# A change to a kernel

A Trainium2 kernel in Tile for eight cores. Each change is traced through the code before it is run; then its result is given, and at the end why.

## The inputs

From the reference program:

~~~python
D_MODEL = 1024
BATCH = 1
SEQ = 1024
DEPTH = 2
GRID_W = 64
CTX_LEN = 256
N_MIXERS = 2
HEAD_DIM = 64
N_HEADS = D_MODEL // HEAD_DIM
A_KV_HEADS = 4
A_GROUPS = N_HEADS // A_KV_HEADS
A_WINDOW = 128
A_BLOCK = 128
A_INNER = N_HEADS * HEAD_DIM
A_KV_DIM = A_KV_HEADS * HEAD_DIM
A_IN_DIM = 2 * A_INNER + 2 * A_KV_DIM
B_KH_MAX = 8
B_KW = 16
B_QW = 16
B_REG_W = 2 * B_KW
B_INNER = N_HEADS * HEAD_DIM
B_IN_DIM = 4 * B_INNER
ROPE_BASE = 10000.0
LN_EPS = 1e-5
NEG_INF = -1e30
DEEPNORM_ALPHA = (2.0 * DEPTH) ** 0.25
DEEPNORM_BETA = (8.0 * DEPTH) ** -0.25
N_LAYERS_A = (DEPTH + 1) // 2
N_LAYERS_B = DEPTH // 2
kernel_name = "hybrid_window_gqa_neighbourhood_diffusion_trunk"
_drawn_inputs = setup_float32
def setup_float32(seed: int = 0) -> dict:
    key = jax.random.key(0)
    ks = jax.random.split(key, 14)
    f32 = jnp.float32
    d = D_MODEL
    return {
        "x": jax.random.normal(ks[0], (BATCH, SEQ, d), f32),
        "c": jax.random.normal(ks[1], (BATCH, d), f32),
        "ctx": jax.random.normal(ks[2], (BATCH, CTX_LEN, d), f32),
        "c_ctx": jax.random.normal(ks[3], (d,), f32),
        "w_ada": jax.random.normal(ks[4], (DEPTH, d, 3 * d), f32) * d ** -0.5,
        "b_ada": 0.01 * jax.random.normal(ks[5], (DEPTH, 3 * d), f32),
        "ln_g": 1.0 + 0.05 * jax.random.normal(ks[6], (DEPTH, d), f32),
        "ln_b": 0.02 * jax.random.normal(ks[7], (DEPTH, d), f32),
        "a_w_in": jax.random.normal(ks[8], (N_LAYERS_A, d, A_IN_DIM), f32) * d ** -0.5,
        "a_w_out": jax.random.normal(ks[9], (N_LAYERS_A, A_INNER, d), f32) * (A_INNER ** -0.5 * DEEPNORM_BETA),
        "a_sink": 0.5 * jax.random.normal(ks[10], (N_LAYERS_A, N_HEADS), f32),
        "b_w_in": jax.random.normal(ks[11], (N_LAYERS_B, d, B_IN_DIM), f32) * d ** -0.5,
        "b_w_out": jax.random.normal(ks[12], (N_LAYERS_B, B_INNER, d), f32) * (B_INNER ** -0.5 * DEEPNORM_BETA),
        "b_rel_bias": 0.5 * jax.random.normal(ks[13], (N_LAYERS_B, N_HEADS, 2 * B_KH_MAX - 1, 2 * B_KW - 1), f32),
    }
def setup_float32(seed=0):
    import zlib
    import numpy as np
    out = dict(_drawn_inputs(seed))
    spreads = {}
    factors = {'b_ada': 8.0, 'a_sink': 34.269, 'b_rel_bias': 4.999, 'ctx': 2.826}
    for name, (base, spread) in spreads.items():
        noise = np.random.default_rng([zlib.crc32(name.encode()), seed]).standard_normal(out[name].shape)
        drawn = base * np.exp(spread * noise) if base else spread * noise
        out[name] = __import__('jax').numpy.asarray(drawn.astype(out[name].dtype))
    for name, factor in factors.items():
        out[name] = (out[name] * factor).astype(out[name].dtype)
    return out
def setup_inputs():
    return {k: jnp.asarray(v).astype(jnp.bfloat16) for k, v in setup_float32(0).items()}
~~~

## The kernel

This version passes the check below. Parts that the changes do not touch are left out, as marked.

~~~python
import math
import ml_dtypes
import numpy as np
import concourse.bass as bass
from concourse.libnrt import get_dma_mask_from_physical, logical_to_physical_core_id
from concourse.replica_groups import CoreAddress
from concourse import mybir
BF = mybir.dt.bfloat16
F32 = mybir.dt.float32
ACT = mybir.ActivationFunctionType
ALU = mybir.AluOpType
NPBF = ml_dtypes.bfloat16
GROUPS = [list(range(8))]
ALPHA = (2.0 * 2) ** 0.25
EPS = 1e-5
CORES = ("core_a", "core_b", "hbm")
CS = (0, 8, 24, 32)
TYPE = (0, 1, 1, 2)
OFF = (0, -8, -16)
NEG = -1e30
def input_shard_spec():
    return {
        "w_ada": (None, None, CORES),
        "b_ada": (None, CORES),
        "b_rel_bias": (None, CORES, None, None),
    }
def rope_tables():
    t = np.arange(1024)
    inv = 10000.0 ** (-np.arange(16) / 16.0)
    ang = np.zeros((64, 1024))
    for d in range(64):
        pos = (t // 64) if d < 32 else (t % 64)
        ang[d] = pos * inv[d % 16]
    ang = np.concatenate([ang, ang], 0)
    return np.cos(ang).astype(NPBF), np.sin(ang).astype(NPBF)
def rope_perm():
    m = np.zeros((128, 128), np.float32)
    for base in range(0, 128, 32):
        for i in range(16):
            m[base + 16 + i, base + i] = -1.0
            m[base + i, base + 16 + i] = 1.0
    return m.astype(NPBF)
def halo_masks():
    kl = np.arange(128)[:, None]
    ql = np.arange(128)[None, :]
    out = np.zeros((2, 128, 2, 128), np.float32)
    out[0, :, 0, :] = kl <= ql
    out[1, :, 1, :] = ql <= kl
    return out.astype(NPBF)
UNITS = ((0, 0, 8, 0, 0), (1, 0, 8, 1, 0), (3, 8, 8, 2, 0), (2, 8, 8, 3, 0), (2, 4, 4, 4, 0), (1, 8, 4, 4, 64))
def nb_masks():
    out = np.zeros((128, 3, 5, 128), np.float32)
    for t, n in ((0, 0), (1, 1), (2, 3)):
        for g, r0, nr, u, col0 in UNITS:
            for r in range(r0, r0 + nr):
                rs = min(max(r - 4, 0), 8)
                for qc in range(16):
                    c = 16 * n + qc
                    cq = min(max(c - 8, 0), 48)
                    for i in range(4):
                        kr = 4 * g + i
                        for kc in range(32):
                            keyc = CS[n] + kc
                            ok = rs <= kr < rs + 8 and cq <= keyc < cq + 16
                            out[i * 32 + kc, t, u, col0 + (r - r0) * 16 + qc] = 0.0 if ok else NEG
    return out.astype(NPBF)
def ap_of(t, off, dims):
    base = t[:] if not isinstance(t, bass.AP) else t
    return bass.AP(base.tensor, base.offset + off, [list(base.ap[0])] + [list(d) for d in dims])
def kernel(tc, ins, outs):
    nc = tc.nc
    PE, V, S, G = nc.tensor, nc.vector, nc.scalar, nc.gpsimd
    SY = nc.sync
    c_ident = nc.inline_tensor(np.eye(128, dtype=np.float32).astype(NPBF), name="c_ident")
    c_perm = nc.inline_tensor(rope_perm(), name="c_perm")
    cosn, sinn = rope_tables()
    c_cos = nc.inline_tensor(cosn, name="c_cos")
    c_sin = nc.inline_tensor(sinn, name="c_sin")
    c_mask = nc.inline_tensor(nb_masks().reshape(128, 1920), name="c_mask")
    c_halo = nc.inline_tensor(halo_masks().reshape(256, 256), name="c_halo")
    scr = nc.dram_tensor("scr_bias", (2, 640), BF)
    pid = SY.partition_id()
    kvh = pid // 2
    def ld(out, in_):
        return tc.keep_in_program_order(SY.dma_start(out=out, in_=in_))
    half = pid % 2
    with tc.sbuf_pool(name="sb", bufs=1) as sb, tc.psum_pool(name="ps", bufs=1) as ps:
        with tc.block(schedule_with_timeline_sim=True):
            def mm2(name="mm"):
                return ps.tile([128, 2, 512], F32, name=name, tag="mm", bufs=2)
            def pj(name="pj"):
                return ps.tile([128, 512], F32, name=name, tag="pj", bufs=3)
            def tp(name="tp"):
                return ps.tile([128, 1024], BF, name=name, tag="tp", bufs=1)
            cin = sb.tile([16, 128], BF, name="cin")
            ld(out=cin[0:8, :], in_=ins["c"][0, :].rearrange("(k p) -> k p", p=128))
            ld(out=cin[8:16, :], in_=ins["c_ctx"][:].rearrange("(k p) -> k p", p=128))
            ident = sb.tile([128, 128], BF, name="ident")
            ld(out=ident[:], in_=c_ident[:, :])
            wada = [sb.tile([128, 8, 384], BF, name=f"wada{i}", tag=f"wada{i}") for i in range(2)]
            ld(out=wada[0][:], in_=ins["w_ada"][0].rearrange("(k p) n -> p k n", p=128))
            oth = sb.tile([38, 128], BF, name="oth")
            ld(out=oth[0:6, :], in_=ins["b_ada"].rearrange("l (j p) -> (l j) p", p=128))
            xrt = sb.tile([128, 7, 1024], BF, name="xrt", tag="big1")
            wa = sb.tile([128, 8, 704], BF, name="wa", tag="wa")
            awin = ins["a_w_in"][0].rearrange("(k p) n -> p k n", p=128)
            def ldx(s, src):
                ld(out=xrt[:, s, :], in_=src)
            ld(out=wa[:, :, 0:64], in_=awin[:, :, bass.ds(kvh * 64 + 1024, 64)])
            for s in range(4):
                ldx(s, ins["x"][0, bass.ds(half * 512 + s * 128, 128), :])
            ct = sb.tile([16, 128], F32, name="ct")
            S.activation(ct[:], cin[:], ACT.Tanh, scale=0.5)
            csl = sb.tile([16, 128], BF, name="csl")
            V.scalar_tensor_tensor(csl[:], ct[:], 1.0, cin[:], ALU.add, ALU.mult)
            cp = tp("cp")
            PE.transpose(cp[:, 0:16], csl[:], ident[0:16, 0:16])
            cT = sb.tile([128, 2, 8], BF, name="cT")
            V.tensor_scalar(cT[:], cp[:, 0:16].rearrange("p (v k) -> p v k", v=2), 0.5, None, ALU.mult)
            cp2 = tp("cp2")
            PE.transpose(cp2[:, 0:6], oth[0:6, :], ident[0:6, 0:6])
            bada = sb.tile([128, 2, 3], F32, name="bada")
            V.tensor_copy(bada[:], cp2[:, 0:6].rearrange("p (l j) -> p l j", l=2))
            ma = [sb.tile([128, 8, 6], F32, name=f"ma{i}") for i in range(2)]
            ml = [sb.tile([128, 3, 2], F32, name=f"ml{i}") for i in range(2)]
            def ada(i):
                mp = pj("mp")
                for j in range(3):
                    for k in range(8):
                        PE.matmul(mp[:, 2 * j:2 * j + 2], wada[i][:, k, 128 * j:128 * j + 128], cT[:, :, k], start=(k == 0), stop=(k == 7))
                V.tensor_tensor(ml[i][:], mp[:, 0:6].rearrange("p (j v) -> p j v", j=3), bada[:, i, :].unsqueeze(2).to_broadcast([128, 3, 2]), ALU.add)
                with tc.collective(replica_groups=GROUPS, shared_outs=[ma[i][:]], sems=1) as cc:
                    inc = cc.remote_dma_broadcast_einops(ma[i][:], ml[i][:].rearrange("p j v -> p (j v)"), remote_sem=cc.sems[0], repeat="R p f -> S p R f")
                    cc.wait_inc(cc.sems[0], inc, acquire=[ma[i][:]])
                m = ma[i][:].rearrange("p r (j v) -> p (r j) v", v=2)
                return [m[:, 8 * j:8 * j + 8, :] for j in range(3)]
            shiftA, scaleA, gateA = ada(0)
            V.tensor_copy(wa[0:1, 0, 128:129], ml[0][0:1, 0, 0:1])
            ld(out=wa[:, :, 128:384], in_=awin[:, :, bass.ds(kvh * 256, 256)])
            perm = sb.tile([128, 128], BF, name="perm")
            ld(out=perm[:], in_=c_perm[:, :])
            cos = sb.tile([128, 640], BF, name="cos", tag="s_cos")
            sin = sb.tile([128, 640], BF, name="sin", tag="s_sin")
            for t_, c_ in ((cos, c_cos), (sin, c_sin)):
                ld(out=t_[:, 0:512], in_=c_[:, bass.ds(half * 512, 512)])
                ld(out=t_[:, 512:640], in_=c_[:, bass.ds(512 - half * 128, 128)])
            ldx(4, ins["ctx"][0, bass.ds(half * 128, 128), :])
            ldx(5, ins["ctx"][0, bass.ds(128 - half * 128, 128), :])
            ld(out=wada[1][:], in_=ins["w_ada"][1].rearrange("(k p) n -> p k n", p=128))
            ldx(6, ins["x"][0, bass.ds(512 - half * 128, 128), :])
            ld(out=wa[:, :, 640:704], in_=awin[:, :, bass.ds(kvh * 64 + 1280, 64)])
            ld(out=wa[:, :, 384:640], in_=awin[:, :, bass.ds(kvh * 256 + 1536, 256)])
            bz = sb.tile([2, 640], BF, name="bz")
            V.memset(bz[:], 0.0)
            ld(out=bz[:, 64:529], in_=ins["b_rel_bias"][0].rearrange("h a b -> h (a b)"))
            hm = sb.tile([128, 2, 128], BF, name="hm")
            ld(out=hm[:].rearrange("p a n -> p (a n)"), in_=c_halo[bass.ds(half * 128, 128), :])
            sink = sb.tile([128, 4], BF, name="sink")
            ld(out=sink[:], in_=ins["a_sink"][0:1, bass.ds(kvh * 4, 4)].to_broadcast([128, 4]))
            ld(out=oth[6:22, :], in_=ins["ln_g"].rearrange("l (k p) -> (l k) p", p=128))
            ld(out=oth[22:38, :], in_=ins["ln_b"].rearrange("l (k p) -> (l k) p", p=128))
            ld(out=scr[:, :], in_=bz[:])
            woa = sb.tile([128, 8, 1024], BF, name="woa", tag="woa")
            ld(out=woa[:], in_=ins["a_w_out"][0].rearrange("(k p) n -> p k n", p=128))
            def late_loads():
                mask = sb.tile([128, 3, 5, 128], BF, name="mask", tag="s_mask")
                V.tensor_scalar(mask[0:1, 0, 0, 0:1], ml[1][0:1, 0, 0:1], 0.0, None, ALU.mult)
                ld(out=mask[:], in_=c_mask[:, :].rearrange("p (t q n) -> p t q n", t=3, q=5))
                TT = sb.tile([128, 2, 376], BF, name="TT")
# ... lines 170 to 174 left out
                xo = sb.tile([128, 1024], BF, name="xo", tag="s_xo")
                ld(out=xo[0:64, :], in_=ins["x"][0, bass.ds(pid * 64, 64), :])
                ld(out=xo[64:128, :], in_=ins["x"][0, bass.ds(pid * 64 + 512, 64), :])
                co = sb.tile([32, 1024], BF, name="co")
                ld(out=co[0:16, :], in_=ins["ctx"][0, bass.ds(pid * 16, 16), :])
                ld(out=co[16:32, :], in_=ins["ctx"][0, bass.ds(pid * 16 + 128, 16), :])
                wb = sb.tile([128, 8, 512], BF, name="wb")
                bwin = ins["b_w_in"][0].rearrange("(k p) n -> p k n", p=128)
                for s in range(4):
                    ld(out=wb[:, :, s * 128:(s + 1) * 128], in_=bwin[:, :, bass.ds(pid * 128 + s * 1024, 128)])
                wob = sb.tile([128, 8, 1024], BF, name="wob")
                ld(out=wob[:], in_=ins["b_w_out"][0].rearrange("(k p) n -> p k n", p=128))
                return mask, TT, xo, co, wb, wob
            G.tensor_copy(wa[:, :, 64:128], wa[:, :, 0:64])
            xT = sb.tile([128, 8, 896], BF, name="xT", tag="big2")
            onep = sb.tile([128, 8, 2], F32, name="onep")
            shb = sb.tile([128, 8, 2], BF, name="shb")
            wv = [sb.tile([128, 8, 704], BF, name=f"wv{v}", tag=f"wv{v}") for v in range(2)]
            bq = sb.tile([128, 5, 2], F32, name="bq")
            bqs = sb.tile([128, 5, 2], F32, name="bqs")
            bv = sb.tile([128, 2, 64], F32, name="bv")
            qT = sb.tile([128, 2, 640], BF, name="qT", tag="s_qT")
            kT = sb.tile([128, 896], BF, name="kT", tag="s_kT")
            gs = sb.tile([128, 2, 640], BF, name="gs", tag="s_gs")
            va = sb.tile([128, 7, 65], BF, name="va")
            G.memset(va[:, :, 64:65], 1.0)
            qraw = sb.tile([128, 2, 512], BF, name="qraw", tag="s_qraw")
            kraw = sb.tile([128, 640], BF, name="kraw", tag="s_kraw")
            es = sb.tile([128, 4], F32, name="es")
            pcx = [sb.tile([128, 2, 2, 640], BF, name=f"pc{c}", tag=f"pc{c}") for c in range(2)]
            platt = sb.tile([128, 4, 2, 2, 384], BF, name="platt", tag="pl")
            plat = [platt[:, j] for j in range(4)]
            phl = sb.tile([128, 2, 2, 256], BF, name="phl")
            NX = 162
            oT = sb.tile([128, 8, NX], BF, name="oT", tag="s_oT")
            G.memset(oT[:, :, 160:162], 0.0)
            oTv = oT[:, :, 0:160].rearrange("p s (c n) -> p c s n", c=2)
            EB = sb.tile([128, 5, 2, 4, 128], BF, name="EB", tag="wv1")
            def warm(n, mov):
                w = mm2("warm")
                for _ in range(n):
                    PE.matmul(w[:, 0, :], ident[:], mov, start=True, stop=True)
            def xtr(b, eng, pool=None):
                t = tp("xt") if pool is None else ps.tile([128, 1024], BF, name="xt", tag="pj", bufs=3)
                for k in range(8):
                    PE.transpose(t[:, k * 128:(k + 1) * 128], xrt[:, b, k * 128:(k + 1) * 128], ident[:])
                def ev():
                    dst = xT[:, :, b * 128:(b + 1) * 128]
                    src = t[:].rearrange("p (k n) -> p k n", k=8)
                    if eng is S:
                        S.copy(dst, src)
                    else:
                        V.tensor_copy(dst, src)
                return ev
            def mod0(lo, hi, ks=8):
                for k in range(ks, 8):
                    S.activation(wv[0][:, k, lo:hi], wa[:, k, lo:hi], ACT.Copy, scale=onep[:, k, 0:1])
                for k in range(ks):
                    V.tensor_scalar(wv[0][:, k, lo:hi], wa[:, k, lo:hi], onep[:, k, 0:1], None, ALU.mult)
            def mod1(lo, hi):
                G.tensor_tensor(wv[1][:, :, lo:hi], wa[:, :, lo:hi], onep[:, :, 1:2].to_broadcast([128, 8, hi - lo]), ALU.mult)
            def bias(j0, j1):
                bp = pj("bp")
                for j in range(j0, j1):
                    for k in range(8):
                        PE.matmul(bp[:, 2 * j:2 * j + 2], wa[:, k, 128 * j:128 * j + 128], shb[:, k, :], start=(k == 0), stop=(k == 7))
                V.tensor_copy(bq[:, j0:j1, :], bp[:, 2 * j0:2 * j1].rearrange("p (j v) -> p j v", v=2))
                if j0 > 0:
                    V.tensor_scalar(bqs[:, j0:j1, :], bq[:, j0:j1, :], 0.125 if j0 == 1 else 0.5, None, ALU.mult)
            def bias_v():
                bvp = pj("bvp")
                for v in range(2):
                    for k in range(8):
                        PE.matmul(bvp[:, v * 64:v * 64 + 64], shb[:, k, v:v + 1].to_broadcast([128, 128]), wa[:, k, 640:704], start=(k == 0), stop=(k == 7))
                V.tensor_copy(bv[:], bvp[:, 0:128].rearrange("p (v n) -> p v n", v=2))
            def proj(j, o, n, v):
                p = pj()
                for k in range(8):
                    PE.matmul(p[:, 0:n], wv[v][:, k, 128 * j:128 * j + 128], xT[:, k, o:o + n], start=(k == 0), stop=(k == 7))
                return p
            def rope_mm(raw, n):
                rp = pj("rp")
                PE.matmul(rp[:, 0:n], perm[:], raw, start=True, stop=True)
                return rp
            def rope_dve(dst, raw, rp, co_, n):
                t2 = sb.tile([128, 512], BF, name="t2", tag="t2", bufs=2)
                V.tensor_tensor(t2[:, 0:n], raw, cos[:, co_:co_ + n], ALU.mult)
                t1 = sb.tile([128, 512], BF, name="t1", tag="t1", bufs=2)
                V.tensor_tensor(t1[:, 0:n], rp[:, 0:n], sin[:, co_:co_ + n], ALU.mult)
                V.tensor_tensor(dst, t1[:, 0:n], t2[:, 0:n], ALU.add)
            def vproj(s0, ns, v):
                vp = pj("vp")
                for b in range(ns):
                    for k in range(8):
                        PE.matmul(vp[:, b * 64:b * 64 + 64], xT[:, k, (s0 + b) * 128:(s0 + b + 1) * 128], wv[v][:, k, 640:704], start=(k == 0), stop=(k == 7))
                V.tensor_tensor(va[:, s0:s0 + ns, 0:64], vp[:, 0:ns * 64].rearrange("p (b n) -> p b n", b=ns),
                                bv[:, v:v + 1, :].to_broadcast([128, ns, 64]), ALU.add)
            def qctx(c):
                p = proj(1 + c, 512, 128, 1)
                S.activation(qT[:, c, 512:640], p[:, 0:128], ACT.Identity, bias=bqs[:, 1 + c, 1:2], scale=0.125)
            def gproj(o, n, v, c, later=False):
                p = proj(3 + c, o, n, v)
                th = sb.tile([128, 512], BF, name="th", tag="th", bufs=2)
                hb = sb.tile([128, 512], BF, name="hb", tag="hb", bufs=2)
                S.activation(th[:, 0:n], p[:, 0:n], ACT.Tanh, bias=bqs[:, 3 + c, v:v + 1], scale=0.5)
                V.tensor_scalar(hb[:, 0:n], p[:, 0:n], bq[:, 3 + c, v:v + 1], 0.5, ALU.add, ALU.mult)
                fin = lambda: V.scalar_tensor_tensor(gs[:, c, o:o + n], th[:, 0:n], 1.0, hb[:, 0:n], ALU.add, ALU.mult)
                if later:
                    return fin
                fin()
            def sc(m, col, j, c, q0, n):
                for r in range(2):
                    PE.matmul(m[:, r, col:col + n], kT[64 * r:64 * r + 64, j * 128:j * 128 + 128], qT[64 * r:64 * r + 64, c, q0:q0 + n], start=True, stop=True)
            def sel(ap, upper):
                st = 1 if upper else -1
                G.affine_select(out=ap, in_=ap, compare_op=ALU.is_ge, fill=0.0, base=0, pattern=[[0, 2], [0, 2], [st, 128]], channel_multiplier=-st)
            def s_ctx(kb, c):
                m = mm2()
                sc(m, 0, 4 + kb, c, 0, 512)
                S.activation(pcx[kb][:, c, :, 0:512], m[:], ACT.Exp)
            def s_mid(j, c):
                m = mm2()
                sc(m, 0, j, c, (j - 1) * 128, 384)
                S.activation(plat[j][:, c, :, :], m[:, :, 0:384], ACT.Exp)
            def s_edge(j):
                m = mm2()
                q0 = 0 if j == 0 else 256
                lo = 128 if j == 0 else 0
                for c in range(2):
                    sc(m, c * 256, j, c, q0, 256)
                S.activation(plat[j][:, :, :, lo:lo + 256].transpose([0, 2, 1, 3]), m[:].rearrange("p r (c n) -> p r c n", c=2), ACT.Exp)
            def s_halo():
                m = mm2()
                for c in range(2):
                    sc(m, c * 256, 6, c, 384, 128)
                    sc(m, c * 256 + 128, 6, c, 0, 128)
                S.activation(phl[:].transpose([0, 2, 1, 3]), m[:].rearrange("p r (c n) -> p r c n", c=2), ACT.Exp)
            def s_ctxq():
                m = mm2()
                for kb in range(2):
                    for c in range(2):
                        sc(m, kb * 256 + c * 128, 4 + kb, c, 512, 128)
                for kb in range(2):
                    S.activation(pcx[kb][:, :, :, 512:640].transpose([0, 2, 1, 3]), m[:, :, kb * 256:kb * 256 + 256].rearrange("p r (c n) -> p r c n", c=2), ACT.Exp)
            def masks(j):
                if j > 0:
                    sel(plat[j][:, :, :, 0:128], True)
                if j < 3:
                    sel(plat[j][:, :, :, 256:384], False)
# ... lines 324 to 332 left out
                            terms.append((phl[:, c, r, 0:128], 6))
                        if b == 0:
                            terms.append((phl[:, c, r, 128:256], 6))
                        rg = op[:, (c * 2 + r) * 65:(c * 2 + r) * 65 + 65]
                        for i, (lt, vi) in enumerate(terms):
                            PE.matmul(rg, lt, va[:, vi, :], start=(i == 0), stop=(i == len(terms) - 1))
                return op
            def den_o(op, esv):
                den = sb.tile([128, 4], F32, name="den", tag="den", bufs=2)
                o4 = op[:, 0:260].rearrange("p (a n) -> p a n", a=4)
                if esv is not None:
                    V.tensor_tensor(den[:], o4[:, :, 64], esv, ALU.add)
                    V.reciprocal(den[:], den[:])
                else:
                    V.reciprocal(den[:], o4[:, :, 64])
                return o4, den
            def mul_o(od):
                o4, den = od
                on = sb.tile([128, 2, 128], BF, name="on", tag="on", bufs=2)
                V.tensor_tensor(on[:].rearrange("p a (h n) -> p (a h) n", h=2), o4[:, :, 0:64], den[:].unsqueeze(2).to_broadcast([128, 4, 64]), ALU.mult)
                return on
            ntr = [0]
            def tr_o(on):
                ntr[0] += 1
                t = tp("ot") if ntr[0] % 3 == 1 else ps.tile([128, 256], BF, name="ot", tag="mm", bufs=2)
                for a in range(2):
                    PE.transpose(t[:, a * 128:a * 128 + 128], on[:, a, :], ident[:])
                return t
            def writeA(b, t):
                tv = t[:, 0:256]
                if b < 4:
                    V.tensor_tensor(oTv[:, :, 2 * b:2 * b + 2, 0:64], tv.rearrange("p (c s n) -> p c s n", c=2, s=2), gs[:, :, b * 128:b * 128 + 128].rearrange("p c (s n) -> p c s n", s=2), ALU.mult)
                else:
                    V.tensor_tensor(oTv[:, :, :, 64:80], tv.rearrange("p (c s n) -> p c s n", c=2, s=8), gs[:, :, 512:640].rearrange("p c (s n) -> p c s n", s=8), ALU.mult)
            with tc.manual_schedule(engines={mybir.EngineType.PE, mybir.EngineType.Activation, mybir.EngineType.DVE}):
                warm(5, ident[:].unsqueeze(1).to_broadcast([128, 4, 128]))
                ev0 = xtr(0, S)
                ev0()
                ev1 = xtr(1, V, 1)
                ev1()
                ev2 = xtr(2, S, 1)
                ev2()
                ev3 = xtr(3, V)
                ev3()
                V.tensor_scalar(onep[:], scaleA, 1.0, None, ALU.add)
                mod0(0, 128, 5)
                V.tensor_copy(shb[:], shiftA)
                mod1(0, 128)
                mod1(128, 384)
                mod1(384, 704)
                warm(3, xrt[:, 3, 0:512])
                mod0(128, 384)
                bias(0, 1)
                pk = proj(0, 0, 512, 0)
                S.activation(kraw[:, 0:512], pk[:], ACT.Identity, bias=bq[:, 0, 0:1])
                bias(1, 3)
                pq = proj(1, 0, 512, 0)
                rk = rope_mm(kraw[:, 0:512], 512)
                S.activation(qraw[:, 0, :], pq[:], ACT.Identity, bias=bqs[:, 1, 0:1], scale=0.125)
                rope_dve(kT[:, 0:512], kraw[:, 0:512], rk, 0, 512)
                pq = proj(2, 0, 512, 0)
                ev4 = xtr(4, S)
                ev4()
                rq = rope_mm(qraw[:, 0, :], 512)
                S.activation(qraw[:, 1, :], pq[:], ACT.Identity, bias=bqs[:, 2, 0:1], scale=0.125)
                rope_dve(qT[:, 0, 0:512], qraw[:, 0, :], rq, 0, 512)
                ev5 = xtr(5, V, 1)
                ev5()
                shiftB, scaleB, gateB = ada(1)
                mask, TT, xo, co, wb, wob = late_loads()
                mod0(384, 704)
                s_mid(1, 0)
                rq = rope_mm(qraw[:, 1, :], 512)
                pk = proj(0, 512, 256, 1)
                S.activation(kT[:, 512:768], pk[:, 0:256], ACT.Identity, bias=bq[:, 0, 1:2])
                s_mid(2, 0)
                rope_dve(qT[:, 1, 0:512], qraw[:, 1, :], rq, 0, 512)
                s_ctx(0, 0)
                bias_v()
                bias(3, 5)
                s_ctx(1, 0)
                vproj(0, 4, 0)
                s_mid(1, 1)
                ev6 = xtr(6, V)
                ev6()
                s_mid(2, 1)
                masks(1)
                pk = proj(0, 768, 128, 0)
# ... lines 421 to 429 left out
                cp3 = tp("cp3")
                PE.transpose(cp3[:, 0:38], oth[:], ident[0:38, 0:38])
                lngb = sb.tile([128, 2, 2, 8], F32, name="lngb")
                V.tensor_copy(lngb[:], cp3[:, 6:38].rearrange("p (a l k) -> p a l k", a=2, l=2))
                lng, lnb = lngb[:, 0], lngb[:, 1]
                g1 = sb.tile([128, 8, 2], F32, name="g1")
                b1 = sb.tile([128, 8, 2], F32, name="b1")
                b1b = sb.tile([128, 8, 2], BF, name="b1b")
                onepB = sb.tile([128, 8, 2], F32, name="onepB")
                V.tensor_scalar(onepB[:], scaleB, 1.0, None, ALU.add)
                V.tensor_tensor(g1[:], onepB[:], lng[:, 0, :].unsqueeze(2).to_broadcast([128, 8, 2]), ALU.mult)
                V.tensor_tensor(b1[:], onepB[:], lnb[:, 0, :].unsqueeze(2).to_broadcast([128, 8, 2]), ALU.mult)
                V.tensor_tensor(b1b[:], b1[:], shiftB, ALU.add)
                gb = sb.tile([128, 8], BF, name="gb")
                V.tensor_copy(gb[:], gateB[:, :, 0])
                lga = sb.tile([128, 2, 8], F32, name="lga")
                V.tensor_scalar(lga[:], lngb[:, :, 0, :], ALPHA, None, ALU.mult)
                bb = sb.tile([128, 4, 2], F32, name="bb")
                bbs = sb.tile([128, 4, 2], F32, name="bbs")
                bvc = sb.tile([128, 128], F32, name="bvc")
# ... lines 450 to 466 left out
                EBA = sb.tile([128, 5, 2, 3, 128], BF, name="EBA", tag="big1")
# ... lines 468 to 483 left out
                grow = sb.tile([128, 1024], BF, name="grow", tag="s_qraw")
                def gate_row(hf):
                    gp = pj("gp")
                    for c in range(4):
                        PE.matmul(gp[:, c * 128:c * 128 + 128], gb[:, 4 * hf + c:4 * hf + c + 1].to_broadcast([128, 128]), ident[:], start=True, stop=True)
                    S.copy(grow[:, hf * 512:hf * 512 + 512], gp[:])
                gate_row(0)
# ... lines 491 to 513 left out
                wbc = sb.tile([128, 8, 256], BF, name="wbc", tag="wbc")
# ... lines 515 to 518 left out
                oall = sb.tile([128, 8, NX], BF, name="oall")
# ... lines 520 to 522 left out
                gT = sb.tile([128, 8, 80], BF, name="gT")
                G.tensor_copy(gT[:, :, 0:64], gateA[:, :, 0:1].to_broadcast([128, 8, 64]))
                G.tensor_copy(gT[:, :, 64:80], gateA[:, :, 1:2].to_broadcast([128, 8, 16]))
                ones = sb.tile([128, 128], BF, name="ones")
                G.memset(ones[:], 1.0 / 1024.0)
                mhalf = sb.tile([128, 1], F32, name="mhalf")
                G.memset(mhalf[:], -0.5)
                axT = sb.tile([128, 2, 8, 80], BF, name="axT")
                t = tp()
                for k in range(8):
                    PE.transpose(t[:, k * 128:(k + 1) * 128], xo[:, k * 128:(k + 1) * 128], ident[:])
                S.mul(axT[:, :, :, 0:64].transpose([0, 2, 1, 3]), t[:].rearrange("p (k t n) -> p k t n", k=8, t=2), ALPHA)
                t = pj("tp2")[:, 0:128].bitcast(BF)
                for k in range(8):
                    PE.transpose(t[:, k * 32:(k + 1) * 32], co[:, k * 128:(k + 1) * 128], ident[0:32, 0:32])
                S.mul(axT[:, :, :, 64:80].transpose([0, 2, 1, 3]), t[:, 0:256].rearrange("p (k t n) -> p k t n", k=8, t=2), ALPHA)
                V.tensor_copy(bb[:], bbp[:, 0:8].rearrange("p (j v) -> p j v", j=4))
                V.tensor_copy(bvc[:], bbp[:, 128:256])
                for k in range(8):
                    V.tensor_scalar(wb[:, k, :], wb[:, k, :], g1[:, k, 0:1], None, ALU.mult)
                V.tensor_scalar(bbs[:, 0, :], bb[:, 0, :], 0.125, None, ALU.mult)
                V.tensor_scalar(bbs[:, 3, :], bb[:, 3, :], 0.5, None, ALU.mult)
                rows = sb.tile([128, 2, 1024], BF, name="rows", tag="s_mask")
                warm(3, xT[:, 0, 0:512])
                z = sb.tile([128, 2, 8, 80], BF, name="z")
                zq = sb.tile([128, 2, 8, 80], BF, name="zq")
                zn = sb.tile([128, 2, 8, 80], BF, name="zn")
                ug = [sb.tile([128, 2, 8, 320], BF, name="ug0", tag="big1"), sb.tile([128, 1, 8, 640], BF, name="ug1", tag="big2")]
                def outp(t, c0, nc_):
                    yp = pj("yp")
                    for c4 in range(nc_):
                        c = c0 + c4
                        for kc in range(8):
                            PE.matmul(yp[:, c4 * 80:c4 * 80 + 80], woa[:, kc, c * 128:c * 128 + 128], oall[:, 2 * (kc // 2) + t, (kc % 2) * 80:(kc % 2) * 80 + 80], start=(kc == 0), stop=(kc == 7))
                    sl = slice(c0, c0 + nc_)
                    V.tensor_tensor(z[:, t, sl, :], yp[:, 0:80 * nc_].rearrange("p (c n) -> p c n", c=nc_), gT[:, sl, :], ALU.mult)
                    V.tensor_tensor(z[:, t, sl, :], z[:, t, sl, :], axT[:, t, sl, :], ALU.add)
                    return lambda: S.activation(zq[:, t, sl, :], z[:, t, sl, :], ACT.Square)
                def stats(t):
                    sa = ps.tile([128, 512], F32, name="sa", tag="tp", bufs=1)
                    for c in range(8):
                        PE.matmul(sa[0:80, 0:1], z[:, t, c, :], ones[:, 0:1], start=(c == 0), stop=(c == 7))
                    mt = sb.tile([80, 4], F32, name=f"mt{t}")
# ... lines 566 to 571 left out
                    rt = sb.tile([80, 1], BF, name=f"rt{t}")
# ... lines 573 to 576 left out
                    mu = sb.tile([128, 80], BF, name=f"mu{t}")
# ... lines 578 to 582 left out
                def norm(t, rt):
                    rb = pj("rb")
                    PE.matmul(rb[:, 0:80], rt[:, 0:1].to_broadcast([80, 128]), ident[0:80, 0:80], start=True, stop=True)
                    rstd = sb.tile([128, 80], BF, name=f"rstd{t}")
                    S.copy(rstd[:], rb[:, 0:80])
                    for hf in range(2):
                        sl = slice(4 * hf, 4 * hf + 4)
                        V.tensor_tensor(zn[:, t, sl], zn[:, t, sl], rstd[:].unsqueeze(1).to_broadcast([128, 4, 80]), ALU.mult)
                V.tensor_copy(rows[0:1, 0, 0:1], oall[0:1, 0, 0:1])
                ld(out=rows[:, 0, :], in_=ins["ln_g"][1:2, :].to_broadcast([128, 1024]))
                ld(out=rows[:, 1, :], in_=ins["ln_b"][1:2, :].to_broadcast([128, 1024]))
                outp(0, 0, 4)()
                outp(0, 4, 2)()
                outp(0, 6, 2)()
                rt0 = stats(0)
                warm(2, z[:, 0].rearrange("p c n -> p (c n)")[:, 0:512])
                norm(0, rt0)
                outp(1, 0, 4)()
                outp(1, 4, 4)()
                pieces = [(ug[0][:, 0], zn[:, 0, 0:4]), (ug[0][:, 1], zn[:, 0, 4:8]), (ug[1][:, 0], zn[:, 1])]
                with tc.collective(replica_groups=GROUPS, shared_outs=[ug[0][:], ug[1][:]], sems=3) as cc:
                    incs = []
                    def bc(i):
                        dst, src = pieces[i]
                        incs.append(cc.remote_dma_broadcast_einops(dst, src.rearrange("p c n -> p (c n)"), remote_sem=cc.sems[i], repeat="R p f -> S p R f"))
                    def uch(f, k):
                        if f == 0:
                            return ug[0][:, k // 4, :, (k % 4) * 80:(k % 4) * 80 + 80]
                        return ug[1][:, 0, :, k * 80:k * 80 + 80]
                    def projB(p, f, j, k0, k1):
                        for k in range(k0, k1):
                            PE.matmul(p, wb[:, k, 128 * j:128 * j + 128], uch(f, k)[:, :, 0:64], start=(k == 0), stop=(k == 7))
                    V.tensor_copy(EBv[:, :, 2, :], EBv[:, :, 1, :])
                    bc(0)
                    bc(1)
                    rt1 = stats(1)
                    cc.wait_inc(cc.sems[0], incs[0], acquire=[pieces[0][0]])
                    acc = {1: mm2("ak")[:, 0, :]}
                    projB(acc[1], 0, 1, 0, 4)
                    norm(1, rt1)
                    bc(2)
                    cc.wait_inc(cc.sems[1], incs[1], acquire=[pieces[1][0]])
                    cc.wait_inc(cc.sems[2], incs[2], acquire=[pieces[2][0]])
                def fold(k0, k1):
                    for k in range(k0, k1):
                        V.tensor_tensor(wob[:, k, :], wob[:, k, :], grow[:], ALU.mult)
                fold(0, 4)
                h1 = sb.tile([128, 8, 2, 64], BF, name="h1", tag="s_oT")
                for c in range(8):
                    G.tensor_scalar(h1[:, c, :, :], zn[:, :, c, 0:64], lga[:, 0, c:c + 1], lga[:, 1, c:c + 1], ALU.mult, ALU.add)
                qB = sb.tile([128, 4, 16, 16], BF, name="qB", tag="s_cos")
                kB = sb.tile([128, 256], BF, name="kB")
                kreg = sb.tile([128, 4, 16, 32], BF, name="kreg", tag="wada0")
                vTB = sb.tile([128, 4, 16, 32], BF, name="vTB", tag="wada1")
                vT = sb.tile([128, 16, 64], BF, name="vT")
                gsB = sb.tile([128, 4, 16, 16], BF, name="gsB", tag="s_sin")
                vreg = sb.tile([128, 18, 2, 65], BF, name="vreg", tag="wa")
                G.memset(vreg[:, :, :, 64:65], 1.0)
                oTB = sb.tile([128, 8, 2, 64], BF, name="oTB", tag="s_qraw")
                pcB = [sb.tile([128, 2, 2, 4, 128], BF, name=f"pcB{c}", tag=f"pc{c}") for c in range(2)]
                PU = sb.tile([128, 4, 2, 4, 128], BF, name="PU", tag="pl")
                PZ = sb.tile([128, 2, 4, 256], BF, name="PZ", tag="wv0")
                G.memset(PZ[:, :, :, 0:64], 0.0)
                G.memset(PZ[:, :, :, 192:256], 0.0)
                def ev_q(p, f):
                    S.activation(qB[:, :, 8 * f:8 * f + 8, :].transpose([0, 2, 1, 3]), p.rearrange("p (r n c) -> p r n c", r=8, n=4), ACT.Identity, scale=0.125, bias=bbs[:, 0, 0:1])
                def ev_k(p, f):
                    for a in range(2):
                        V.tensor_scalar(kreg[:, 2 * a:2 * a + 2, 8 * f:8 * f + 8, :], ap_of(p, CS[2 * a], [[8, 2], [64, 8], [1, 32]]), bb[:, 1, 0:1], None, ALU.add)
                def ev_v(p, f):
                    S.activation(vT[:, 8 * f:8 * f + 8, :].rearrange("p r c -> p (r c)"), p, ACT.Identity, bias=bb[:, 2, 0:1])
                    for a in range(2):
                        G.tensor_copy(vTB[:, 2 * a:2 * a + 2, 8 * f:8 * f + 8, :], ap_of(vT, 512 * f + CS[2 * a], [[8, 2], [64, 8], [1, 32]]))
                def ev_g(p, f):
                    pr = p.rearrange("p (r n c) -> p r n c", r=8, n=4)
                    th = sb.tile([128, 512], BF, name="th", tag="th", bufs=2)
                    S.activation(th[:].rearrange("p (n r c) -> p r n c", n=4, r=8), pr, ACT.Tanh, bias=bbs[:, 3, 0:1], scale=0.5)
                    hb = sb.tile([128, 512], BF, name="hb", tag="hb", bufs=2)
                    V.tensor_scalar(hb[:].rearrange("p (n r c) -> p r n c", n=4, r=8), pr, bb[:, 3, 0:1], 0.5, ALU.add, ALU.mult)
                    return lambda: V.scalar_tensor_tensor(gsB[:, :, 8 * f:8 * f + 8, :].rearrange("p n r c -> p n (r c)"), th[:].rearrange("p (n x) -> p n x", n=4), 1.0, hb[:].rearrange("p (n x) -> p n x", n=4), ALU.add, ALU.mult)
                def ctx_k(f):
                    p = pj("ck")
                    for k in range(8):
                        PE.matmul(p[:, 0:128], wbc[:, k, 0:128], uch(f, k)[:, :, 64:80], start=(k == 0), stop=(k == 7))
                    V.tensor_scalar(kB[:, 128 * f:128 * f + 128], p[:, 0:128], bb[:, 1, 1:2], None, ALU.add)
                ucx = sb.tile([128, 8, 256], BF, name="ucx", tag="s_ucx")
                for hh in range(2):
                    G.tensor_copy(ucx[:, 4 * hh:4 * hh + 4, 0:128].rearrange("p k (r t) -> p k r t", r=8), ug[0][:, hh].rearrange("p r (k t) -> p k r t", k=4)[:, :, :, 64:80])
                G.tensor_copy(ucx[:, :, 128:256].rearrange("p k (r t) -> p k r t", r=8), ug[1][:, 0].rearrange("p r (k t) -> p k r t", k=8)[:, :, :, 64:80])
                def ctx_v(f):
                    vp = pj("vp")
                    for k in range(8):
                        PE.matmul(vp[:, 0:128], ucx[:, k, 128 * f:128 * f + 128], wbc[:, k, 128:256], start=(k == 0), stop=(k == 7))
                    V.tensor_tensor(vreg[:, 16 + f, :, 0:64], vp[:, 0:128].rearrange("p (h n) -> p h n", h=2), bvc[:].rearrange("p (h n) -> p h n", h=2), ALU.add)
                def u_ctx(c, f):
                    m = mm2()
                    for h in range(2):
                        PE.matmul(m[:, h, :], kB[64 * h:64 * h + 64, 128 * c:128 * c + 128], qB[64 * h:64 * h + 64, :, 8 * f:8 * f + 8, :].rearrange("p n r c -> p n (r c)"), start=True, stop=True)
                    S.activation(pcB[c][:, :, f, :, :].rearrange("p h n q -> p h (n q)"), m[:], ACT.Exp)
                def u_reg(u):
                    m = mm2()
                    for g, r0, nr, u_, col in UNITS:
                        if u_ != u:
                            continue
                        for n in range(4):
                            for h in range(2):
                                PE.matmul(m[:, h, n * 128 + col:n * 128 + col + 16 * nr], kreg[64 * h:64 * h + 64, n, 4 * g:4 * g + 4, :].rearrange("p r c -> p (r c)"),
                                          qB[64 * h:64 * h + 64, n, r0:r0 + nr, :].rearrange("p r c -> p (r c)"), start=True, stop=True)
                    if u < 4:
                        dst = PU[:, u].rearrange("p h n q -> p h (n q)")
                        S.activation(dst, m[:], ACT.Exp)
                        return lambda: V.tensor_tensor(dst, dst, EB[:, u].rearrange("p h n q -> p h (n q)"), ALU.mult)
                    dst = PZ[:, :, :, 64:192]
                    S.activation(dst, m[:].rearrange("p h (n q) -> p h n q", n=4), ACT.Exp)
                    return lambda: V.tensor_tensor(dst, dst, EB[:, u], ALU.mult)
                def vtr(g):
                    t = tp("vt")
                    for n in range(4):
                        PE.transpose(t[:, n * 128:n * 128 + 128], vTB[:, n, 4 * g:4 * g + 4, :].rearrange("p r c -> p (r c)"), ident[:])
                    return lambda: V.tensor_copy(vreg[:, 4 * g:4 * g + 4, :, 0:64], t[:, 0:512].rearrange("p (n h d) -> p n h d", n=4, h=2))
                def pvB(a, n0):
                    op = pj("op")
                    for i_, n in enumerate((n0, n0 + 1)):
                        for h in range(2):
                            terms = [(pcB[c][:, h, a, n, :], 16 + c) for c in range(2)]
                            if a == 0:
                                terms = [(PU[:, 0, h, n, :], n), (PU[:, 1, h, n, :], 4 + n), (PZ[:, h, n, 0:128], 8 + n)] + terms
                            else:
                                terms = [(PU[:, 3, h, n, :], 8 + n), (PU[:, 2, h, n, :], 12 + n), (PZ[:, h, n, 128:256], 4 + n)] + terms
                            r = op[:, (i_ * 2 + h) * 65:(i_ * 2 + h) * 65 + 65]
                            for i, (lt, vi) in enumerate(terms):
                                PE.matmul(r, lt, vreg[:, vi, h, :], start=(i == 0), stop=(i == len(terms) - 1))
                    return op
                def writeB(a, n0, t):
                    V.tensor_tensor(oTB[:, :, a, 16 * n0:16 * n0 + 32].rearrange("p s (n c) -> p n s c", n=2), t[:, 0:256].rearrange("p (n s c) -> p n s c", n=2, s=8), gsB[:, n0:n0 + 2, 8 * a:8 * a + 8, :], ALU.mult)
# ... lines 718 to 775 left out
                op1 = pvB(0, 2)
                on0 = mul_o(den_o(op0, None))
                op2 = pvB(1, 0)
                t0_ = tr_o(on0)
                d1 = den_o(op1, None)
                on1 = mul_o(d1)
                t1_ = tr_o(on1)
                op3 = pvB(1, 2)
                d2 = den_o(op2, None)
                writeB(0, 0, t0_)
                on2 = mul_o(d2)
                t2_ = tr_o(on2)
                d3 = den_o(op3, None)
                writeB(0, 2, t1_)
                on3 = mul_o(d3)
# ... lines 791 to 793 left out
            oallB = sb.tile([128, 8, 128], BF, name="oallB", tag="s_kraw")
# ... lines 795 to 797 left out
            with tc.manual_schedule(engines={mybir.EngineType.PE, mybir.EngineType.Activation, mybir.EngineType.DVE}):
                hn = sb.tile([128, 1024], BF, name="hn", tag="s_qT")
                xs = sb.tile([128, 512], BF, name="xs", tag="s_kT")
                tz = sb.tile([128, 512], F32, name="tz", tag="s_ucx")
                st6 = sb.tile([128, 2, 6], F32, name="st6")
                mv = sb.tile([128, 4], F32, name="mv")
                yps = [pj("y2"), pj("y2")]
                for hf in range(2):
                    for c in range(4):
                        PE.matmul(yps[hf][:, c * 128:c * 128 + 128], h1[:, 4 * hf + c, :, :].rearrange("p t n -> p (t n)"), ident[:], start=(c == 0), stop=False)
                warm(6, vTB[:, 0].rearrange("p r c -> p (r c)"))
                for hf in range(2):
# ... lines 810 to 812 left out
                V.bn_aggr(mv[:, 0:2], st6[:].rearrange("p a b -> p (a b)"))
                V.tensor_scalar(mv[:, 3:4], mv[:, 1:2], EPS, None, ALU.add)
                G.tensor_tensor(mv[:, 2:3], mv[:, 3:4], mhalf[:], ALU.pow)
                V.scalar_tensor_tensor(tz[:], yps[0][:], mv[:, 0:1], rows[:, 0, 0:512], ALU.subtract, ALU.mult)
# ... lines 817 to 820 left out
        hg = sb.tile([128, 2, 8, 512], BF, name="hg", tag="woa")
        V.tensor_tensor(hn[:, 512:1024], xs[:], rows[:, 1, 512:1024], ALU.add)
        with tc.collective(replica_groups=GROUPS, shared_outs=[hg[:]], sems=4) as cc:
            for arm in tc.SwitchCoreId([mybir.EngineType.Pool], n=128):
# ... lines 825 to 829 left out
                for hf in range(2):
                    cc.remote_dma(hg[:, hf, r, :], hn[:, 512 * hf:512 * hf + 512], remote_sem=cc.sems[2 * (r // 4) + hf], pid=dst.pnc, routing_id=dst.rid, dma_engine_mask=masks[r])
                if r == 0:
                    for g in range(2):
                        for hf in range(2):
                            cc.wait_inc(cc.sems[2 * g + hf], sum(m.bit_count() for m in masks[4 * g:4 * g + 4]), acquire=[hg[:, hf, 4 * g:4 * g + 4, :]])
        ov = outs[0][0].rearrange("(t r p) (h n) -> t h p r n", t=2, r=8, h=2)
        with tc.If(pid == 0):
            for hf in range(2):
                for g in range(2):
                    for t in range(2):
                        SY.dma_start(out=ov[t, hf][:, 4 * g:4 * g + 4, :], in_=hg[64 * t:64 * t + 64, hf, 4 * g:4 * g + 4, :])
~~~

## The check

Each version is built for the chip and then run in the instruction-level simulator with its race detector on. The run must end, and the outputs must be finite and agree with the reference within bounds. A version can fail by a data race, a semaphore race, a deadlock, NaN or inf, wrong values, a read of memory that it has not written, or a refusal by the build. The simulator fills memory that was never written with NaN and refuses most reads of bytes that still belong to an earlier tile. Tile gives a tile its slot at its first write; tiles of one tag take their slots in the order in which the code first writes them, while other ready work may be reordered; a deadlock over slots is found when the kernel is built.

## Change 1, to the kernel above

~~~diff
--- before.py
+++ after.py
@@ -79,12 +79,24 @@
     c_mask = nc.inline_tensor(nb_masks().reshape(128, 1920), name="c_mask")
     c_halo = nc.inline_tensor(halo_masks().reshape(256, 256), name="c_halo")
     scr = nc.dram_tensor("scr_bias", (2, 640), BF)
-    pid = SY.partition_id()
-    kvh = pid // 2
     def ld(out, in_):
         return tc.keep_in_program_order(SY.dma_start(out=out, in_=in_))
-    half = pid % 2
     with tc.sbuf_pool(name="sb", bufs=1) as sb, tc.psum_pool(name="ps", bufs=1) as ps:
+        wada = [sb.tile([128, 8, 384], BF, name="wada0"), None]
+        cin = sb.tile([16, 128], BF, name="cin")
+        ident = sb.tile([128, 128], BF, name="ident")
+        oth = sb.tile([38, 128], BF, name="oth")
+        SY.dma_start(out=wada[0][:], in_=ins["w_ada"][0].rearrange("(k p) n -> p k n", p=128))
+        S.dma_start(out=cin[0:8, :], in_=ins["c"][0, :].rearrange("(k p) -> k p", p=128))
+        S.dma_start(out=cin[8:16, :], in_=ins["c_ctx"][:].rearrange("(k p) -> k p", p=128))
+        S.dma_start(out=ident[:], in_=c_ident[:, :])
+        S.dma_start(out=oth[0:6, :], in_=ins["b_ada"].rearrange("l (j p) -> (l j) p", p=128))
+        act0 = sb.tile([128, 1], F32, name="act0")
+        G.memset(act0[:], 0.0)
+        S.activation(act0[:], act0[:], ACT.Tanh)
+        pid = SY.partition_id()
+        kvh = pid // 2
+        half = pid % 2
         with tc.block(schedule_with_timeline_sim=True):
             def mm2(name="mm"):
                 return ps.tile([128, 2, 512], F32, name=name, tag="mm", bufs=2)
@@ -92,15 +104,7 @@
                 return ps.tile([128, 512], F32, name=name, tag="pj", bufs=3)
             def tp(name="tp"):
                 return ps.tile([128, 1024], BF, name=name, tag="tp", bufs=1)
-            cin = sb.tile([16, 128], BF, name="cin")
-            ld(out=cin[0:8, :], in_=ins["c"][0, :].rearrange("(k p) -> k p", p=128))
-            ld(out=cin[8:16, :], in_=ins["c_ctx"][:].rearrange("(k p) -> k p", p=128))
-            ident = sb.tile([128, 128], BF, name="ident")
-            ld(out=ident[:], in_=c_ident[:, :])
-            wada = [sb.tile([128, 8, 384], BF, name=f"wada{i}", tag=f"wada{i}") for i in range(2)]
-            ld(out=wada[0][:], in_=ins["w_ada"][0].rearrange("(k p) n -> p k n", p=128))
-            oth = sb.tile([38, 128], BF, name="oth")
-            ld(out=oth[0:6, :], in_=ins["b_ada"].rearrange("l (j p) -> (l j) p", p=128))
+            wada[1] = sb.tile([128, 8, 384], BF, name="wada1", tag="wada1")
             xrt = sb.tile([128, 7, 1024], BF, name="xrt", tag="big1")
             wa = sb.tile([128, 8, 704], BF, name="wa", tag="wa")
             awin = ins["a_w_in"][0].rearrange("(k p) n -> p k n", p=128)
@@ -372,10 +376,10 @@
                 ev1()
                 ev2 = xtr(2, S, 1)
                 ev2()
-                ev3 = xtr(3, V)
+                ev3 = xtr(3, S)
                 ev3()
                 V.tensor_scalar(onep[:], scaleA, 1.0, None, ALU.add)
-                mod0(0, 128, 5)
+                mod0(0, 128, 6)
                 V.tensor_copy(shb[:], shiftA)
                 mod1(0, 128)
                 mod1(128, 384)
@@ -632,7 +636,9 @@
                     G.tensor_scalar(h1[:, c, :, :], zn[:, :, c, 0:64], lga[:, 0, c:c + 1], lga[:, 1, c:c + 1], ALU.mult, ALU.add)
                 qB = sb.tile([128, 4, 16, 16], BF, name="qB", tag="s_cos")
                 kB = sb.tile([128, 256], BF, name="kB")
-                kreg = sb.tile([128, 4, 16, 32], BF, name="kreg", tag="wada0")
+                pzk = sb.tile([128, 4096], BF, name="pzk", tag="wv0")
+                PZ = pzk[:, 0:2048].rearrange("p (h n q) -> p h n q", h=2, n=4)
+                kreg = pzk[:, 2048:4096].rearrange("p (n r c) -> p n r c", n=4, r=16)
                 vTB = sb.tile([128, 4, 16, 32], BF, name="vTB", tag="wada1")
                 vT = sb.tile([128, 16, 64], BF, name="vT")
                 gsB = sb.tile([128, 4, 16, 16], BF, name="gsB", tag="s_sin")
@@ -641,7 +647,6 @@
                 oTB = sb.tile([128, 8, 2, 64], BF, name="oTB", tag="s_qraw")
                 pcB = [sb.tile([128, 2, 2, 4, 128], BF, name=f"pcB{c}", tag=f"pc{c}") for c in range(2)]
                 PU = sb.tile([128, 4, 2, 4, 128], BF, name="PU", tag="pl")
-                PZ = sb.tile([128, 2, 4, 256], BF, name="PZ", tag="wv0")
                 G.memset(PZ[:, :, :, 0:64], 0.0)
                 G.memset(PZ[:, :, :, 192:256], 0.0)
                 def ev_q(p, f):
~~~

### Trace

1. The diff, hunk by hunk.
 - Prologue: `pid`, `kvh` and `half` move below five DMAs issued ahead of `tc.block` (one on SY, four on the Activation queue). `wada[0]`, `cin`, `ident` and `oth` are created there. A new `act0` [128,1] F32 gets a Pool memset and a Tanh.
 - Block head: the old five loads go. `wada[1]` is filled into the list with tag `wada1`. Tag `wada0` is no longer named.
 - Phase A: `ev3` moves from V to S, and `mod0(0, 128, 5)` becomes `mod0(0, 128, 6)`.
 - Phase B: `kreg` leaves tag `wada0`. `pzk` [128,4096] BF on tag `wv0` holds `PZ` and `kreg` as two views.
 - The old `PZ` tile is removed.

2. Names. Is any value used before it exists? `kvh` first appears in `ld(out=wa[:, :, 0:64], ...)` and `half` in the `ldx` loop; both are inside the block, after `half = pid % 2`. The `ld` helper uses neither. `tc.If(pid == 0)` at the end still sees `pid`. The list starts as `[tile, None]`. `ada(0)` reads `wada[0]`; `wada[1]` is assigned before `ld(out=wada[1][:], ...)` and before `ada(1)`. No `None` is indexed.

3. Instructions ahead of the block. Is work allowed outside `tc.block`, and may a tile cross the border? The kernel's tail writes `hn[:, 512:1024]` from `xs` and `rows` outside the block, on tiles made inside it, so tile tracking spans the border in that direction. Here the direction is the reverse, with the pool `sb` still open around both. Consumers include `ct` and `csl` from `cin`, the transposes from `ident` and `oth[0:6]`, and `ada(0)` from `wada[0]`. Each is a tracked read of a tile with a DMA writer, so Tile puts a wait on the DMA's semaphore.

4. Bytes of the moved loads. `cin` rows 0:8 and 8:16 make all 16 rows. `oth[0:6]` comes from the Activation queue, while rows 6:22 and 22:38 still come from `ld`: 6 + 16 + 16 = 38, all rows. The writers name disjoint rows, so no order between the two queues is needed. The transpose `cp3` reads all of `oth` and depends on all three. `wada[0]` is [128, 8, 384], and its source rearranges to the same shape. These are plain copies without cast; the Trainium skill's DMA page allows plain DMAs from SP and ACT, both HWDGE. Losing `keep_in_program_order` costs only order, since no two of these DMAs touch the same bytes.

5. `act0`. Is the in-place Tanh reading unwritten bytes? `G.memset(act0[:], 0.0)` writes all 128 elements first, and the Activation read is a tracked read-after-write across engines. tanh(0) is 0. SBUF is legal for Pool and Activation. Nothing reads the result, and no slot is shared. On S its neighbours are the four DMA issues before it and `ct` after; the memset depends on nothing, so S cannot stall for ever.

6. Slots of tags. `wada0` (8·384·2 = 6144 B) was shared with `kreg` (4096 B); now only `wada[0]` holds those bytes, so no release is awaited there. `wv0` is sized by `wv[0]`: 8·704·2 = 11264 B. `pzk` needs 4096·2 = 8192 B, which fits. The pool grows only by `act0`, 4 B plus padding; the rest of the total is unchanged.

7. `wv0` hand-over. Can `pzk` land while `wv[0]` is still read, or wait for ever? `wv[0]` is written by `mod0` and read by `proj(..., 0)`, `gproj` with v=0 and `vproj` with v=0, all phase A work on PE. `pzk` is first written by a PZ memset on Pool or by `ev_k` on V, both created after the broadcast of `ug`. The old `PZ` took the same slot behind the same readers. `kreg` now also waits for them, but those PE reads precede the phase B projections that feed `ev_k`, so the wait points backwards in the manual PE order. No cycle arises.

8. View arithmetic. `PZ`: 2·4·256 = 2048 elements at 0. First element 0; a middle one, h=1, n=0, at 1024; the last, h=1, n=3, q=255, at 1024+768+255 = 2047. `kreg`: 4·16·32 = 2048 at 2048; first 2048, middle n=2, r=0 at 3072, last 2048+1536+480+31 = 4095. The views are disjoint and end inside the row.

9. Uses of the views. The views are access patterns, not tiles; do printed uses accept that? `PZ[:, :, :, 0:64]` and `kreg[64 * h:64 * h + 64, n, 4 * g:4 * g + 4, :]` are plain slices, as `m[:, 8 * j:8 * j + 8, :]` is on the rearranged `ma`. The second's `(r c)` merge has steps 32 and 1, so it stays mergeable into 128 contiguous elements. Dim 0 still steps one row, as the Trainium skill's SBUF page demands. `ap_of` is given `p` and `vT`, not `kreg`.

10. Definedness inside `pzk`. Memsets fill q 0:64 and 192:256, and `u_reg(4)` fills 64:192, so `PZ[:, h, n, 0:128]` and `128:256` are complete. `ev_k` with f=0 writes rows 0:8 and f=1 rows 8:16, for a=0 and 1 regions 0:2 and 2:4. The region-u matmuls read `kreg` rows 4g to 4g+3, which those fill. Pool, V, S and PE meet on one tile but in disjoint halves; overlaps within a half are tracked as before. Lines 718 to 775, which order these calls, are left out.

11. `ev3` on S. PE order is xtr 0, 1, 2, 3. Tag `tp` has one slot: xtr 3 needs `ev0`, which is first on S. S runs ev0, ev2, ev3, then `mod0`'s scaled copies, which await `onep` from V; V reaches `onep` after `ev1` alone. xtr 4 needs ev3's release, and ev3 needs only PE. `S.copy` reads a BF PSUM tile, which the Trainium skill's PSUM page allows for reads of any dtype. No ring closes.

12. `mod0(0, 128, 6)`. S takes k = 6, 7 and V takes k = 0 to 5: eight chunks, each once. Both compute wa·onep into `wv[0]` in BF. `proj` reads all eight after tracked writes.

13. Weighing. The riskiest new access is `kreg` in the upper half of `pzk`; `kreg = pzk[:, 2048:4096]` beside `PZ = pzk[:, 0:2048]` closes it, with phase A's reads of `wv[0]` ahead. Tiles made ahead of the block carry a small remaining doubt about the builder. No fault was found; the forecast is a pass.

Verdict before the run: it passes the check (chance of passing: 85 in 100).

### Result

The version passed the check.

## Why change 1 passed

A near version deadlocked:

~~~text
concourse.bass_interp.DeadlockException: Deadlock detected!
Tile kreg_1302 (needed by I-1338, InstTensorScalarPtr from kernel.py::654) is waiting for a slot of tag 'wada0' of pool 'sb' (bufs=1); all of that tag's slots are held by wada0_100.
If the tiles on a line above must be live at the same time, raise bufs= for their tag or give some of them another tag.
Core 0, ins I-1339, InstTensorScalarPtr from kernel.py::654 deadlocked waiting for instruction I-1338, InstTensorScalarPtr from kernel.py::654 to start in instruction I-1339
[cut]
~~~

From that version to this one:

~~~diff
--- before.py
+++ after.py
@@ -83,5 +83,5 @@
         return tc.keep_in_program_order(SY.dma_start(out=out, in_=in_))
     with tc.sbuf_pool(name="sb", bufs=1) as sb, tc.psum_pool(name="ps", bufs=1) as ps:
-        wada = [sb.tile([128, 8, 384], BF, name=f"wada{i}", tag=f"wada{i}") for i in range(2)]
+        wada = [sb.tile([128, 8, 384], BF, name="wada0"), None]
         cin = sb.tile([16, 128], BF, name="cin")
         ident = sb.tile([128, 128], BF, name="ident")
@@ -105,4 +105,5 @@
             def tp(name="tp"):
                 return ps.tile([128, 1024], BF, name=name, tag="tp", bufs=1)
+            wada[1] = sb.tile([128, 8, 384], BF, name="wada1", tag="wada1")
             xrt = sb.tile([128, 7, 1024], BF, name="xrt", tag="big1")
             wa = sb.tile([128, 8, 704], BF, name="wa", tag="wa")
@@ -636,5 +637,7 @@
                 qB = sb.tile([128, 4, 16, 16], BF, name="qB", tag="s_cos")
                 kB = sb.tile([128, 256], BF, name="kB")
-                kreg = sb.tile([128, 4, 16, 32], BF, name="kreg", tag="wada0")
+                pzk = sb.tile([128, 4096], BF, name="pzk", tag="wv0")
+                PZ = pzk[:, 0:2048].rearrange("p (h n q) -> p h n q", h=2, n=4)
+                kreg = pzk[:, 2048:4096].rearrange("p (n r c) -> p n r c", n=4, r=16)
                 vTB = sb.tile([128, 4, 16, 32], BF, name="vTB", tag="wada1")
                 vT = sb.tile([128, 16, 64], BF, name="vT")
@@ -645,5 +648,4 @@
                 pcB = [sb.tile([128, 2, 2, 4, 128], BF, name=f"pcB{c}", tag=f"pc{c}") for c in range(2)]
                 PU = sb.tile([128, 4, 2, 4, 128], BF, name="PU", tag="pl")
-                PZ = sb.tile([128, 2, 4, 256], BF, name="PZ", tag="wv0")
                 G.memset(PZ[:, :, :, 0:64], 0.0)
                 G.memset(PZ[:, :, :, 192:256], 0.0)
~~~

The change creates five tiles ahead of `tc.block`, so the weakest place is any slot that such a tile shares with a tile first written inside the block.

The near version shows the break. There `wada[0]` was already created in the prologue with tag `wada0`, and `kreg` still carried `tag="wada0"`. The message says `kreg_1302` waits for a slot of that tag, "all of that tag's slots are held by wada0_100", needed by I-1338, a V instruction at the `kreg` write. With one slot, `kreg` could be placed only if `wada[0]` were released. The message shows that the slot was still held; that its creation and write outside the block are what kept it held inside is likely, not stated.

The passing version takes away the sharing. `name="wada0"` has no other tile on its tag, and `kreg` becomes `pzk[:, 2048:4096]`, beside `PZ` at `pzk[:, 0:2048]`, in one tile on tag `wv0`. That slot's earlier holder, `wv[0]`, is created and written inside the block, so its release can be met after the phase A projections. `wada[1]`, whose tag `vTB` reuses, is also created inside the block. `cin`, `ident`, `oth` and `act0` share a tag with no printed tile. The deciding rule, one live holder per slot of a tag, comes from the message.

On a chip. No chip run of this version is shown, and a pass in the simulator leaves that open.

The trace in hindsight. The forecast was right. Step 6 decided it: `wada0` now "holds those bytes, so no release is awaited there". It did not say why sharing would have been fatal; step 3 looked at tiles crossing the block's border for data waits only, not for slot release. Step 6 is also right that the pool grows only by `act0` and its padding: `kreg`, 4096 B, left the 6144 B slot of `wada0`, which keeps its size, and with `PZ` it makes 8192 B, which fits in `wv0`'s 11264 B. Steps 10 and 7 rested partly on left-out lines 718 to 775 and on the old order of PZ. The pass settles the doubt in step 13 about tiles made ahead of the block.

To carry over. When a tile's creation and first write move ahead of a Tile block, look for every later tile inside the block that shares its tag, and check that the slot can be released to it, not only that the data is waited for.
